# A change to a kernel

A Trainium2 kernel in raw Bass. Each change is traced through the code before it is run; then its result is given, and at the end why.

## The inputs

From the reference program:

~~~python
D_MODEL = 1024
BATCH = 1
SEQ = 512
DEPTH = 2
DEEPNORM_ALPHA = (2 * DEPTH) ** 0.25
DEEPNORM_BETA = (8 * DEPTH) ** -0.25
LN_EPS = 1e-5
CONV_CH = D_MODEL
CONV_WIDTH = 31
SSM_INNER = D_MODEL
SSM_HEAD_DIM = 64
SSM_HEADS = SSM_INNER // SSM_HEAD_DIM
SSM_GROUPS = 2
SSM_HPG = SSM_HEADS // SSM_GROUPS
SSM_STATE = 128
SSM_CONV = 4
SSM_CHUNK = 128
SSM_XBC = SSM_INNER + 2 * SSM_GROUPS * SSM_STATE
EVEN_IN = 2 * CONV_CH + SSM_INNER + SSM_XBC + SSM_HEADS
EVEN_MIX = CONV_CH + SSM_INNER
GLA_HEADS = 4
GLA_DK_TOTAL = D_MODEL // 2
GLA_DV_TOTAL = D_MODEL
GLA_DK = GLA_DK_TOTAL // GLA_HEADS
GLA_DV = GLA_DV_TOTAL // GLA_HEADS
GLA_RANK = 16
GLA_TAU = 16.0
GLA_CHUNK = 64
ODD_IN = 2 * GLA_DK_TOTAL + 2 * GLA_DV_TOTAL + GLA_RANK
MEM_LEN = 256
XA_HEADS = 4
XA_HEAD_DIM = D_MODEL // XA_HEADS
D_FF = 4 * D_MODEL
N_EVEN = (DEPTH + 1) // 2
N_ODD = DEPTH // 2
DEPTH_2 = 1
HEAD_DIM = 64
BLOCK = 128
RMS_EPS = 1e-6
SUBLN_EPS = 1e-5
A_HEADS = 4
B_HEADS = 8
B_KV_HEADS = 2
def setup_inputs(seed=0):
    out = dict(first_inputs(seed))
    for name, value in second_inputs(seed + 1).items():
        if name != "x":
            out[name + "_2"] = value
    return out
def setup_inputs(seed=0):
    import zlib
    import numpy as np
    out = dict(_drawn_inputs(seed))
    spreads = {}
    factors = {'even_conv_b': 8.0,
     'even_conv_ln_g': 8.0,
     'even_conv_ln_b': 8.0,
     'even_ssm_conv_b': 8.0,
     'even_d_skip': 8.0,
     'even_ssm_norm_g': 8.0,
     'odd_b_gate': 5.228,
     'odd_head_norm_g': 8.0,
     'b_forget_2': 8.0,
     'lambda_q1_2': 8.0,
     'lambda_k1_2': 6.87,
     'lambda_q2_2': 5.862,
     'lambda_k2_2': 4.373,
     'subln_gain_2': 4.721,
     'sinks_2': 6.835}
    for name, (base, spread) in spreads.items():
        noise = np.random.default_rng([zlib.crc32(name.encode()), seed]).standard_normal(out[name].shape)
        drawn = base * np.exp(spread * noise) if base else spread * noise
        out[name] = __import__('jax').numpy.asarray(drawn.astype(out[name].dtype))
    for name, factor in factors.items():
        out[name] = (out[name] * factor).astype(out[name].dtype)
    return out
~~~

## The kernel

This version passes the check below. Parts that the changes do not touch are left out, as marked.

~~~python
from contextlib import ExitStack
import concourse.bass as bass
from concourse import mybir
F32 = mybir.dt.float32
F32R = mybir.dt.float32r
ALU = mybir.AluOpType
ACT = mybir.ActivationFunctionType
AX = mybir.AxisListType
P = 128
T = 512
TT = T // P
D = 1024
KC = D // P
PANEL = 256
# ... lines 15 to 18 left out
CONV_W = 31
SSM_W = 4
SH = 16
# ... lines 22 to 26 left out
GH = 4
GV = 256
RAW_SLOTS = 2
W_SLOTS = 4
FM, TM, TM_MEM, FM_MEM, UP = "fm", "tm", "tm_mem", "fm_mem", "up"
RMA, RMB = "rows_a", "rows_b"
P1, P2, P5, P7, P6, P4, P3 = PRODUCTS = ("a11 b11", "a12 b21", "s1 t1", "s3 t3", "s2 t2", "a22 t4", "s4 b22")
LOADED_QUARTER = {P1: (0, 0), P2: (512, 0), P5: (0, 0), P7: (0, 512), P3: (512, 512)}
SUMMED_WEIGHT = {P5: 0, P7: 1, P6: 2, P4: 3}
QUARTERED = 3
MLP_PANELS = 4 + len(PRODUCTS)
def weight_plan():
    plan = []
    def add(stage, weight, row, cols, kind):
        for c in cols:
            plan.append((stage, weight, row, c, kind))
    def rows(stage, weight, row, at=0, halves=2):
        for c in range(at, at + 512 * halves, 512):
            add(stage, weight, row, [c], RMA)
            add(stage, weight, row + 512, [c], RMB)
# ... lines 47 to 56 left out
    def mlp(i):
        for q in range(4):
            add(f"mlp{i}", f"mlp_w1{i}", 0, range(q * D, (q + 1) * D, PANEL), FM)
            if q < QUARTERED:
                for kind in PRODUCTS:
                    row, col = LOADED_QUARTER.get(kind, (0, None))
# ... lines 63 to 75 left out
    add("xv1b", "xa_w_v1", 0, [2 * PANEL, 3 * PANEL], TM_MEM)
    attention(1)
# ... lines 78 to 98 stand in the diff
    rows("w_o", "w_o_2", 0)
    return plan
PLAN = weight_plan()
NPANEL = len(PLAN)
FIRST_PANEL = {}
for _n, _p in enumerate(PLAN):
# ... lines 105 to 112 stand in the diff
SHIFT_W = T + 28
CHUNK0, _c = [], 0
for _n, _p in enumerate(PLAN):
# ... lines 116 to 118 left out
    CHUNK0.append(_c)
    _c += panel_chunks(_p)
# ... lines 121 to 128 stand in the diff
RAW_AT, LOADS, _ring = [], [], 0
for _n, _p in enumerate(PLAN):
    if _p[4] in (P7, P3):
# ... lines 132 to 134 left out
    elif _p[4] in (P6, P4):
        RAW_AT.append(RAW_AT[_n - 4])
    else:
# ... lines 138 to 144 stand in the diff
def free_at(n):
    kind = PLAN[n][4]
# ... lines 147 to 157 left out
def stage_chunk(name):
    return CHUNK0[FIRST_PANEL[name]]
# ... lines 160 to 233 left out
for _g, _name, _n in PARAMS:
# ... lines 235 to 237 left out
def stage_end_chunk(name):
    last = max(n for n, p in enumerate(PLAN) if p[0] == name)
    return CHUNK0[last] + panel_chunks(PLAN[last])
# ... lines 241 to 243 left out
for _name, _n in Y_FILLS:
# ... lines 245 to 250 left out
VG_SUMS = ["s1", "s2", "s3", "s4"]
# ... lines 252 to 254 left out
def build(nc, w, out):
    with ExitStack() as ctx:
# ... lines 257 to 263 left out
        w_hi = sb("w_hi", [P, W_SLOTS, KC, P], F32R)
        w_lo = sb("w_lo", [P, W_SLOTS, KC, P], F32R)
        def shared(name, shape, dt, at):
            return nc.alloc_sbuf_tensor_at(name, shape, dt, offset=at)
        x_at = nc.sbuf_base
        x_hi = sb("x_hi", [P, KC, T], F32R)
        x_lo = sb("x_lo", [P, KC, T], F32R)
        y_hi = sb("y_hi", [P, KC, T], F32R)
        y_lo = sb("y_lo", [P, KC, T], F32R)
# ... lines 273 to 278 stand in the diff
        work = sb("work", [P, WN])
        assert nc.sbuf_base == work_at + 4 * WN
# ... lines 281 to 294 left out
        fold8 = sb("fold8", [16, 8])
        row16 = sb("row16", [P, 3, SH])
        cst = sb("cst", [P, 4])
        mxs = sb("mxs", [P, 3, 4])
        rs = sb("rs", [P, 3, 4])
        sm = sb("sm", [P, 20, SH])
# ... lines 301 to 311 left out
        w_hi_ready, w_lo_ready = sem("w_hi_ready"), sem("w_lo_ready")
        chunk_done = sem("chunk_done")
        chunk_free = [sem(f"chunk_free{i}") for i in range(GEMM_BANKS)]
        aux_done = sem("aux_done")
        aux_free = [sem(f"aux_free{i}") for i in range(AUX_BANKS)]
        pieces_used = sem("pieces_used")
# ... lines 318 to 330 left out
        S = {n: sem(n) for n in names}
        block = ctx.enter_context(nc.Block())
        def area(at, *shape):
            n = 1
            for s in shape:
                n *= s
            v = work[:, at:at + n]
            if len(shape) == 2:
                v = v.rearrange("p (a b) -> p a b", b=shape[1])
            elif len(shape) == 3:
                v = v.rearrange("p (a b c) -> p a b c", b=shape[1], c=shape[2])
            return v
# ... lines 343 to 390 left out
        GB = area(12288, T)
# ... lines 392 to 396 left out
        QK = area(0, KC, T)
        BV = area(4096, TT, T)
        VT = QK[:, 5, :]
        BG = area(6144, TT, T)
# ... lines 401 to 412 left out
        YT = area(12288, TT, T)
        EX = area(14336, 2, 2, T)
        PT = area(16384, 2, T)
# ... lines 416 to 421 stand in the diff
        def unit_slot(b, u):
# ... lines 423 to 435 left out
        def raw_value(n):
            return 16 * sum(2 if PLAN[m][4] == UP or PLAN[m][0] == "conv_in" else 4 if PLAN[m][1] == "w_in_2q" else 1
                            for m in LOADS[:LOADS.index(n) + 1] if RAW_AT[m] == RAW_AT[n])
        def raw_panel(n):
# ... lines 440 to 446 stand in the diff
            return QUARTERS[:, s - RAW_B12, :] if s >= RAW_B12 else raw[:, s, :, :].rearrange("p k n -> p (k n)")
        def hidden_part(name):
            j = 2 * (int(name[-1]) - 1)
            row, col = dict(a12=(4, 0), a22=(4, PANEL), a2=(4, 0), s1=(0, PANEL), s2=(0, 0), s4=(4, 0))[name[:-2]]
# ... lines 451 to 481 left out
        def vg_operand(name):
            k, tok = dict(a11=(0, 0), a12=(4, 0), a21=(0, 1), a22=(4, 1), s1=(0, 0), s2=(4, 0), s3=(0, 1), s4=(4, 1))[name]
            hi, lo = (x_hi, x_lo) if name[0] == "a" else (y_hi, y_lo)
            v = (slice(None), slice(k, k + 4), slice(tok * PANEL, tok * PANEL + PANEL))
            return hi[v], lo[v]
        def chunk_end(n):
            return CHUNK0[n] + panel_chunks(PLAN[n])
        def piece(tile, s):
            return tile[:, s % W_SLOTS, :, :].rearrange("p k n -> p (k n)")
        def raw_piece(n, j):
            return raw_row(n)[:, 1024 * j:1024 * j + 1024]
        def wait_chunk(eng, c):
            eng.wait_ge(chunk_done, c + 1)
            return psum[c % GEMM_BANKS]
        def wait_aux(eng, key):
            eng.wait_ge(aux_done, AUX[key] + 1)
            return paux[AUX[key] % AUX_BANKS]
        def chunk_read(eng, c):
            eng.wait_ge(chunk_free[c % GEMM_BANKS], c // GEMM_BANKS + 1)
        def aux_read(eng, *key):
            eng.wait_ge(aux_free[AUX[key] % AUX_BANKS], AUX[key] // AUX_BANKS + 1)
        def free_chunk(ins, c):
            ins.then_inc(chunk_free[c % GEMM_BANKS], 1)
        def free_aux(ins, key):
            ins.then_inc(aux_free[AUX[key] % AUX_BANKS], 1)
        @block.sync
        def _(sp):
            def load(n):
                stage, name, row, col, kind = PLAN[n]
                s = RAW_AT[n]
                before = [m for m in LOADS[:LOADS.index(n)] if RAW_AT[m] == s]
# ... lines 513 to 519 stand in the diff
                        chunk_read(sp, stage_end_chunk("xk1b") - 1)
                    else:
                        sp.wait_ge(aux_done, AUX[("xpv", 1, 2 * XH - 1)] + 1)
# ... lines 523 to 537 left out
                if stage == "conv_in":
                    for half in range(2):
                        src = w[name][0:D, half * D + col:half * D + col + P].rearrange("(k p) n -> p k n", p=P)
                        sp.dma_start(raw[:, s, :, half * P:half * P + P], src).then_inc(raw_loaded[s], 16)
# ... lines 542 to 593 left out
        def _(pool):
            steps = [0]
            def step(ins):
                steps[0] += 1
                ins.then_inc(pool_step, 1)
                pool.wait_ge(pool_step, steps[0])
# ... lines 600 to 670 left out
            pool.wait_ge(w_lo_ready, 2 * (unit_panel(0, QUARTERED - 1) + len(PRODUCTS)))
# ... lines 672 to 681 left out
            step(pool.affine_select(out=RB[:, 0:P], in_=RB[:, 0:P], compare_op=ALU.is_ge, fill=NEG, base=-1,
                                    pattern=[[1, P]], channel_multiplier=-1))
# ... lines 684 to 689 stand in the diff
            at = dict(panel=0, chunk=0, aux=0, gate=0, mem=0, dst=None)
            def next_chunk():
                c = at["chunk"]
                if c >= GEMM_BANKS:
                    pe.wait_ge(chunk_free[c % GEMM_BANKS], c // GEMM_BANKS)
                at["chunk"] += 1
                return psum[c % GEMM_BANKS]
            def next_aux(*key):
                a = at["aux"]
                assert AUX_PLAN[a] == key, (AUX_PLAN[a], key)
                if a >= AUX_BANKS:
                    pe.wait_ge(aux_free[a % AUX_BANKS], a // AUX_BANKS)
                at["aux"] += 1
                return paux[a % AUX_BANKS]
            def w_ready(upto):
                pe.wait_ge(w_lo_ready, upto)
            def product3(dst, a_hi, a_lo, b_hi, b_lo, first, last):
                pe.matmul(dst, a_hi, b_hi, start=first, stop=False)
                pe.matmul(dst, a_hi, b_lo, start=False, stop=False)
                return pe.matmul(dst, a_lo, b_hi, start=False, stop=last)
            def gemm(stage, hi, lo, ready=None, panels=None, wide=None):
# ... lines 711 to 933 left out
            def summed_columns(dst, rows, fold):
                return pe.matmul(dst, rows, fold, start=True, stop=True)
# ... lines 936 to 1141 left out
                def values(hd):
                    aux_read(pe, name, "T", hd, 0)
                    aux_read(pe, name, "T", hd, 1)
                    pe.wait_ge(S["part_lo"], 8 * i + MEMORY_PARTS.index(("v", hd)) + 1)
                    for j in (2 * hd, 2 * hd + 1):
                        dst, cols = next_aux("xpv", i, j), slice(j % 2 * P, j % 2 * P + P)
                        for m in range(2):
                            p = 2 * (hd % 2) + m
                            ins = product3(dst[:, :], VM_HI[hd][:, m, cols], VM_LO[hd][:, m, cols], PTX_HI[:, p, :],
                                           PTX_LO[:, p, :], m == 0, m == 1)
                        ins.then_inc(aux_done, 1)
# ... lines 1153 to 1394 left out
            def values_by_tokens(stage):
                n = at["panel"]
                for t in range(TT):
                    tok = slice(t * P, (t + 1) * P)
                    dst = next_chunk()
                    for k in range(KC):
# ... lines 1401 to 1407 left out
                        if t == TT - 1 and k % 2 and k < KC - 1:
                            ins.then_inc(pieces_used, 1)
                        if k == 4 and t + 1 < TT:
# ... lines 1411 to 1419 stand in the diff
                for m in range(2):
                    a = 64 * m
                    pe.matmul(next_aux("A", "S", u, m)[:, 0:(t + 1) * P], QK[a:a + 64, hd, t * P:(t + 1) * P],
                              QK[a:a + 64, 4 + hd, 0:(t + 1) * P], start=True, stop=True).then_inc(aux_done, 1)
            def turns_a(u, dst, g):
                row = unit_pair("a", u)[:, 0, :]
# ... lines 1426 to 1428 left out
            def values_a(u, dst):
                hd, t = u
                e = UNIT[("A", u)] % 2
                for kt in range(t + 1):
                    ins = pe.matmul(dst[:, 0:P], PT[:, e, kt * P:(kt + 1) * P], BV[:, kt, hd * P:(hd + 1) * P],
                                    start=(kt == 0), stop=(kt == t))
# ... lines 1435 to 1450 stand in the diff
                    a = 64 * g
                    lo_key = max(t - 1, 0) * P
                    off = P if t == 0 else 0
                    pe.matmul(next_aux("B", "S", u, g)[:, off:256], QK[a:a + 64, j, t * P:(t + 1) * P],
                              QK[a:a + 64, 4, lo_key:(t + 1) * P], start=True, stop=True).then_inc(aux_done, 1)
            def turns_b(u, dst, _):
                row = unit_row("b", u)
                for g in range(2):
                    for kk in range(1 if u[1] == 0 else 0, 2):
                        s = slice(g * 256 + kk * P, g * 256 + (kk + 1) * P)
                        ins = turn(dst[:, s], row[:, s])
                return ins
# ... lines 1463 to 1468 stand in the diff
                        ins = pe.matmul(dst[:, g * 64:(g + 1) * 64], PT[:, e, s],
                                        BV[:, t - 1 + kk, g * 64:(g + 1) * 64],
                                        start=(kk == (1 if t == 0 else 0)), stop=(kk == 1))
                return ins
# ... lines 1473 to 1507 stand in the diff
                for s in range(t + 1):
# ... lines 1509 to 1511 left out
            def scores_c(u):
                pr, t = u
                for g in range(2):
                    a = 64 * g
                    pe.matmul(next_aux("C", "S", u, g)[:, 0:(t + 1) * P], QK[a:a + 64, pr, t * P:(t + 1) * P],
                              QK[a:a + 64, 4 + pr, 0:(t + 1) * P], start=True, stop=True).then_inc(aux_done, 1)
# ... lines 1518 to 1547 left out
        def _(act):
            at = dict(step=0, split=0, gate=0, ln=0, sq=0, high=0)
            def step(ins):
                at["step"] += 1
                ins.then_inc(act_step, 1)
                act.wait_ge(act_step, at["step"])
            def product_done(n):
                i, q = (0 if PLAN[n][0] == "mlp0" else 1), quarter_unit(n) % QUARTERED
                if q == QUARTERED - 1:
                    act.wait_ge(aux_done, AUX[("held", i, 1 + 2 * (PLAN[n][4] == P6))] + 1)
                else:
                    act.wait_ge(pieces_used, ROW_PIECES[n] + 2)
            def split_chunk():
                s = at["split"]
                if s < 2 * NPANEL:
                    n = s // 2
                    if PLAN[n][4] in SUMMED_WEIGHT:
                        act.wait_ge(S["weight_sum"], 64 * quarter_unit(n) + 16 * SUMMED_WEIGHT[PLAN[n][4]] + 16)
                    else:
                        act.wait_ge(raw_loaded[RAW_AT[n]], 16 if s == 0 else raw_value(n))
                    if s >= W_SLOTS:
                        done = (s - W_SLOTS) // 2
                        if PLAN[done][4] in (FM, FM_MEM):
                            act.wait_ge(chunk_done, CHUNK0[done] + (s % 2) + 1)
                        elif PLAN[done][4] == UP:
                            act.wait_ge(chunk_done, CHUNK0[done] + 2 * (s % 2) + 2)
                        elif PLAN[done][4] == RMA:
                            act.wait_ge(pieces_used, ROW_PIECES[done] + s % 2 + 1)
                        elif PLAN[done][4] == RMB and s % 2 == 0:
# ... lines 1577 to 1583 stand in the diff
                    if PLAN[n][4] in (RMA, RMB) or PLAN[n][4] in PRODUCTS:
                        act.activation(piece(w_hi, s), raw_piece(n, s % 2), ACT.Copy).then_inc(w_hi_ready, 1)
# ... lines 1586 to 1590 left out
            def split_to(panel):
                while at["split"] < min(2 * panel + 2, 2 * NPANEL):
                    split_chunk()
# ... lines 1594 to 1598 left out
            def rows_split(stage, base=0, half=0, normed=0):
                split_chunks(2 * (FIRST_PANEL[stage] + base + 2 * half) + (7 - normed if half else 7))
            def operand_hi(dst, src, done, scale=1.0):
                act.activation(dst, src, ACT.Identity, scale=scale).then_inc(done, 1)
# ... lines 1603 to 1613 left out
            def logs():
                act.preload_act_table_set("natural_log_exp_and_others")
# ... lines 1616 to 2263 left out
            for t in range(TT):
# ... lines 2265 to 2267 left out
                if t == TT - 2:
                    split_to(FIRST_PANEL["qk_a"])
# ... lines 2270 to 2327 stand in the diff
                    bank = wait_chunk(act, c)
# ... lines 2329 to 2350 stand in the diff
                def exps(u):
# ... lines 2352 to 2365 left out
                def square_unit(n):
                    hd, t = us[n]
                    aux_read(act, "A", "PV", us[n])
                    col = t * 4 + hd
                    act.activation(PT[:, UNIT[("A", us[n])] % 2, 0:P], YT[:, t, hd * P:(hd + 1) * P], ACT.Square,
                                   accum_out=sm[:, 8, col:col + 1]).then_inc(S["y_squared"], 1)
                    act.wait_ge(S["y_squared"], n + 1)
                first = FIRST_PANEL[f"gm_{b}"]
                def gate_rows(upto):
                    while at["gate"] < upto:
# ... lines 2376 to 2386 stand in the diff
                        if f < KC - 1:
# ... lines 2388 to 2393 left out
                for n, u in enumerate(us):
# ... lines 2395 to 2401 left out
                    elif b == "b":
                        lo = P if u[1] == 0 else 0
# ... lines 2404 to 2470 left out
        def _(dve):
            at = dict(step=0, split=0, prod=0, tap=0, ln=0, sq=0, hr=0, xh=0, yh=0, ph=0, lh=0, ws=0, hsum=0, hlow=0)
            def step(ins):
                at["step"] += 1
                ins.then_inc(dve_step, 1)
                dve.wait_ge(dve_step, at["step"])
# ... lines 2477 to 2492 left out
            def split_to(panel):
                while at["split"] < min(2 * panel + 2, 2 * NPANEL):
                    split_chunk()
# ... lines 2496 to 2546 left out
            def rows_split(stage, base=0, half=0, normed=0):
                split_chunks(2 * (FIRST_PANEL[stage] + base + 2 * half) + (7 - normed if half else 7))
# ... lines 2549 to 2612 left out
            def over(v, n):
                return v.unsqueeze(1).broadcast_to([P, n, v.shape[1]])
# ... lines 2615 to 3286 left out
            filled_columns("m1", "xv1b", FIRST_PANEL["xq1"])
# ... lines 3288 to 3308 stand in the diff
                elif i == 1:
                    v = VG_PLAIN["s3"]
                    low("s1")
                    step(dve.tensor_tensor(v, h11, h21, ALU.subtract))
                    step(dve.tensor_tensor(v, v, l11, ALU.add))
                    dve.tensor_tensor(v, v, l21, ALU.subtract).then_inc(S["vg_sum"], 1)
# ... lines 3315 to 3327 stand in the diff
                    for t in range(2):
                        bank = wait_chunk(dve, chunk_of(kind, t))
                        ins = dve.tensor_tensor(v[:, t, :], v[:, t, :], bank[:, :], sign)
                        if last:
                            free_chunk(ins, chunk_of(kind, t))
                        else:
                            at["step"] += 1
                            ins.then_inc(dve_step, 1)
# ... lines 3336 to 3371 stand in the diff
            step(dve.tensor_tensor(prod, lq[:, :, 0, :], lq[:, :, 1, :], ALU.mult))
# ... lines 3373 to 3376 left out
            step(dve.tensor_scalar(lam[:, 3:4], par_col("subln_gain_2"), 0.8, None, ALU.mult))
# ... lines 3378 to 3392 stand in the diff
                    aux_read(dve, "cc")
                    step(dve.tensor_scalar(R[:, 0:P], R[:, 384:512], NEG / 10, NEG, ALU.is_le, ALU.mult))
                def maxima(u):
# ... lines 3396 to 3407 left out
                    elif b == "b":
                        row = unit_row(b, u)
# ... lines 3410 to 3421 left out
                    else:
# ... lines 3423 to 3429 left out
                        last = EX[:, e, :, n - P:n]
# ... lines 3431 to 3449 left out
                def values(u, last):
                    hd, t = u
                    e = unit_slot(b, u)
                    bank = wait_aux(dve, (B, "PV", u))
                    if b == "a":
                        ins = dve.tensor_scalar(YT[:, t, hd * P:(hd + 1) * P], bank[:, 0:P], rs[:, e, 2:3], None,
                                                ALU.mult)
                    elif b == "b":
# ... lines 3458 to 3469 stand in the diff
                        dve.engine_nop().then_inc(S["y_tm_ready"], 1)
                def gated(n):
# ... lines 3472 to 3475 left out
                    dve.tensor_tensor(YT[:, t, s], YT[:, t, s], BG[:, t, s], ALU.mult).then_inc(dve_step, 1)
# ... lines 3477 to 3574 left out
        elif n in ("ln_g", "ln_b", "final_gain_2"):
# ... lines 3576 to 3588 left out
~~~

## The check

Each version is built for the chip and then run in the instruction-level simulator with its race detector on. The run must end, and the outputs must be finite and agree with the reference within bounds. A version can fail by a data race, a semaphore race, a deadlock, NaN or inf, wrong values, a read of memory that it has not written, or a refusal by the build. The simulator fills memory that was never written with NaN and refuses most reads of bytes that still belong to an earlier tile. The race detector takes semaphore waits and drains, with what follows from them, as order. Queue order serves between TensorE's matmuls and transposes, except in the row-tile case below; on another engine it does not order a compute instruction's write after an earlier compute instruction's read, whatever the distance. It also counts as data races, when nothing orders them, two engines on one PSUM bank and 32-partition quadrant, reads included; two matmuls from different row tiles of one tiling mode into one bank and quadrant; and two Pool instructions in which different Q7 cores both read or both write the same 16 partitions, the cores being counted from each operand's start partition. A wait on an engine's compute instruction covers its earlier compute instructions. Most reads of SBUF or PSUM bytes last written under another tensor's name are refused, padding included.

## Change 1, to the kernel above

~~~diff
--- before.py
+++ after.py
@@ -78,21 +78,21 @@
     mlp(1)
     base = dict(a=0, b=2048, c=3328, gm=5384)
     for n, b in enumerate("abc"):
+        def blocks(stage, first, second):
+            for kind in PRODUCTS:
+                row, col = LOADED_QUARTER.get(kind, (0, None))
+                add(stage, "w_in_2", row, [{0: first, 512: second, None: None}[col]], kind)
         if b == "b":
+            add("kv_b", "w_in_2", 0, [base["b"] + 512], "kv")
             add("qk_b", "w_in_2q", 0, [base["b"], base["b"] + PANEL], FM)
-            add("kv_b", "w_in_2", 0, [base["b"] + 512], "kv")
-            rows("g_b", "w_in_2", 0, base["b"] + 768, 1)
         else:
             if b == "a":
                 rows("v_a", "w_in_2", 0, base[b] + D, 1)
             add(f"qk_{b}", "w_in_2", 0, range(base[b], base[b] + D, PANEL), FM)
-            g = base[b] + D + 512 + (8 if b == "c" else 0)
             if b == "a":
-                rows("g_a", "w_in_2", 0, g, 1)
+                blocks("gg_a", base["a"] + D + 512, base["b"] + 768)
             else:
-                for kind in PRODUCTS:
-                    row, col = LOADED_QUARTER.get(kind, (0, None))
-                    add("vg_c", "w_in_2", row, [{0: base[b] + D, 512: g, None: None}[col]], kind)
+                blocks("vg_c", base["c"] + D, base["c"] + D + 512 + 8)
         g = base["gm"] + n * D
         add(f"gm_{b}", "w_in_2", 0, range(g, g + D, PANEL), FM)
         add(f"up_{b}", f"w_up_{b}_2", 0, [0, 512], UP)
@@ -105,8 +105,9 @@
     FIRST_PANEL.setdefault(_p[0], _n)
 CHUNKS = {FM: 2, TM: 2, FM_MEM: 2, TM_MEM: 1, UP: 4, "kv": 2, RMA: 0, RMB: 4,
           P1: 0, P2: 2, P5: 2, P7: 2, P6: 0, P4: 2, P3: 2}
+BLOCK_STAGES = dict(a="gg_a", c="vg_c")
 def panel_chunks(p):
-    return 2 if p[0] == "vg_c" and p[4] in (P1, P6) else CHUNKS[p[4]]
+    return 2 if p[0] in BLOCK_STAGES.values() and p[4] in (P1, P6) else CHUNKS[p[4]]
 DVE_BLOCKS = 6
 CONV_STEPS = DVE_BLOCKS // 2 * (CONV_W - 1)
 SHIFTS = 4
@@ -121,8 +122,8 @@
 ROW_PIECES, _r = [], 0
 for _n, _p in enumerate(PLAN):
     ROW_PIECES.append(_r)
-    _r += 1 if _p[0] == "vg_c" else {RMA: 2, RMB: 1, P1: 2, P2: 1, P5: 1, P7: 1, P6: 2, P4: 1, P3: 1}.get(_p[4], 0)
-    if _p[4] in (P1, P6) and _p[0] != "vg_c":
+    _r += 1 if _p[0] in BLOCK_STAGES.values() else {RMA: 2, RMB: 1, P1: 2, P2: 1, P5: 1, P7: 1, P6: 2, P4: 1, P3: 1}.get(_p[4], 0)
+    if _p[4] in (P1, P6) and _p[0] not in BLOCK_STAGES.values():
         _q = sum(1 for p in PLAN[:_n + 1] if p[4] == P1) % QUARTERED
         _r -= _q == 0
 RAW_B12, RAW_B22, RAW_T1 = RAW_SLOTS, RAW_SLOTS + 1, RAW_SLOTS + 2
@@ -138,7 +139,7 @@
         RAW_AT.append(_ring % RAW_SLOTS)
         _ring += 1
     if _p[4] in (P5, P7, P3):
-        _early = LOADS.index(_n - PRODUCTS.index(_p[4]) - (2 if _p[0] == "vg_c" else 3))
+        _early = LOADS.index(_n - PRODUCTS.index(_p[4]) - (2 if _p[0] in BLOCK_STAGES.values() else 3))
         LOADS.insert(_early + 1 + (P5, P7, P3).index(_p[4]), _n)
     elif _p[3] is not None:
         LOADS.append(_n)
@@ -273,6 +274,7 @@
         assert nc.sbuf_base == x_at + 4 * 4 * KC * T
         x_plain = shared("x_plain", [P, 2, KC, T], F32, x_at)
         y_plain = shared("y_plain", [P, KC * T], F32, x_at + 3 * 4 * KC * T)
+        gates_b = shared("gates_b", [P, TT, T], F32, x_at + (2 * KC + 4) * 4 * T)
         h = sb("h", [P, TT, D])
         WN = 18432
         work_at = nc.sbuf_base
@@ -416,6 +418,8 @@
         GATE = h[:, :, :].rearrange("p a b -> p (a b)").rearrange("p (k n) -> p k n", n=T)
         VG_QUARTERS = h[:, :, :].rearrange("p a b -> p (a b)").rearrange("p (a b) -> p a b", b=2 * D)
         VG_PLAIN = dict(s1=area(14336, 4, PANEL), s2=area(15360, 4, PANEL), s3=area(16384, 4, PANEL), s4=area(14336, 4, PANEL))
+        GATES_OF = dict(a=BG, b=gates_b, c=BG)
+        BLOCK_RESULTS = dict(a=(BG, area(8192, TT, T)), c=(BV, BG))
         NC = area(17408, T)
         RB = area(17408, 2 * P)
         R = area(17920, T)
@@ -440,7 +444,7 @@
             return raw[:, RAW_AT[n], :, :]
         def raw_row(n):
             s = RAW_AT[n]
-            if PLAN[n][0] == "vg_c" and s >= RAW_B12:
+            if PLAN[n][0] in BLOCK_STAGES.values() and s >= RAW_B12:
                 return area(12288, 2 * D) if s == RAW_T1 else VG_QUARTERS[:, s - RAW_B12, :]
             if s == RAW_T1:
                 return T1
@@ -513,7 +517,9 @@
                 if before:
                     sp.wait_ge(w_lo_ready, free_at(before[-1]))
                 if kind in (P5, P7, P3) and not (before and PLAN[before[-1]][0] == stage):
-                    if stage == "vg_c":
+                    if stage == "gg_a":
+                        sp.wait_ge(S["spilled"], 16)
+                    elif stage == "vg_c":
                         sp.wait_ge(S["merged_ready"], KC)
                         sp.wait_ge(aux_done, AUX[("Bt", 3)] + 1)
                     elif stage == "mlp0":
@@ -684,6 +690,7 @@
             pool.drain().then_inc(consts_ready, 1)
             for q in range(QUARTERED):
                 weight_sums(unit_panel(1, q))
+            weight_sums(FIRST_PANEL["gg_a"])
             weight_sums(FIRST_PANEL["vg_c"])
         @block.tensor
         def _(pe):
@@ -1411,9 +1418,33 @@
                             turn_tokens(t + 1)
                     ins.then_inc(chunk_done, 1)
                 at["panel"] = n + 2
+            def block_products(b, following={}):
+                n0, before = at["panel"], 4 * "ac".index(b)
+                for kind in PRODUCTS:
+                    n = n0 + PRODUCTS.index(kind)
+                    assert PLAN[n][0] == BLOCK_STAGES[b] and PLAN[n][4] == kind
+                    hi, lo = vg_operand(kind.split()[0])
+                    dst = [next_chunk() for _ in range(2)]
+                    if kind[0] == "s":
+                        pe.wait_ge(S["vg_low"], before + VG_SUMS.index(kind.split()[0]) + 1)
+                    for j in range(2):
+                        w_ready(2 * n + j + 1)
+                        for t in range(2):
+                            for kk in range(2):
+                                k = 2 * j + kk
+                                cols, tok = slice(512 * kk, 512 * kk + 512), slice(t * P, (t + 1) * P)
+                                ins = product3(dst[t][:, :], hi[:, k, tok], lo[:, k, tok], piece(w_hi, 2 * n + j)[:, cols],
+                                               piece(w_lo, 2 * n + j)[:, cols], k == 0, k == 3)
+                            if j == 1:
+                                ins.then_inc(chunk_done, 1)
+                            elif t == 1:
+                                ins.then_inc(pieces_used, 1)
+                    if kind in following:
+                        following[kind]()
+                at["panel"] = n0 + len(PRODUCTS)
             values_by_tokens("v_a")
             gemm("qk_a", x_hi, x_lo)
-            gemm_rows("g_a", x_hi, x_lo, halves=1)
+            block_products("a")
             chunk_read(pe, stage_end_chunk("qk_a") - 1)
             def scores_a(u):
                 hd, t = u
@@ -1435,16 +1466,15 @@
                 return ins
             units("a", [(hd, t) for hd in range(4) for t in range(TT)], scores_a, turns_a, values_a)
             turned_output("At", "a", 0)
+            gemm("kv_b", x_hi, x_lo)
             gemm("qk_b", x_hi, x_lo)
-            gemm("kv_b", x_hi, x_lo)
             def turned_values():
                 chunk_read(pe, stage_end_chunk("kv_b") - 1)
                 dst = next_aux("vb")
                 for t in range(TT):
                     ins = turn(dst[:, t * P:(t + 1) * P], VT[:, t * P:(t + 1) * P])
                 ins.then_inc(aux_done, 1)
-            gemm_rows("g_b", x_hi, x_lo, halves=1, between=turned_values)
-            aux_read(pe, "vb")
+            turned_values()
             def scores_b(u):
                 j, t = u
                 for g in range(2):
@@ -1463,6 +1493,8 @@
             def values_b(u, dst):
                 j, t = u
                 e = UNIT[("B", u)] % 2
+                if u == (0, 0):
+                    aux_read(pe, "vb")
                 for g in range(2):
                     for kk in range(1 if t == 0 else 0, 2):
                         s = slice(g * 256 + kk * P, g * 256 + (kk + 1) * P)
@@ -1473,35 +1505,15 @@
             units("b", [(hd, t) for hd in range(4) for t in range(TT)], scores_b, turns_b, values_b)
             turned_output("Bt", "b", 1)
             gemm("qk_c", x_hi, x_lo)
+            def forget_rows():
+                aux_read(pe, "fc_rows")
+                dst = next_aux("fc")
+                for t in range(TT):
+                    ins = summed_columns(dst[:, 8 * t:8 * t + 8], NC[0:16, t * P:(t + 1) * P], fold8[:, :])
+                ins.then_inc(aux_done, 1)
             small_rows("fc_rows", 2, 8)
-            n0 = at["panel"]
-            for kind in PRODUCTS:
-                n = n0 + PRODUCTS.index(kind)
-                assert PLAN[n][0] == "vg_c" and PLAN[n][4] == kind
-                hi, lo = vg_operand(kind.split()[0])
-                dst = [next_chunk() for _ in range(2)]
-                if kind[0] == "s":
-                    pe.wait_ge(S["vg_low"], VG_SUMS.index(kind.split()[0]) + 1)
-                for j in range(2):
-                    w_ready(2 * n + j + 1)
-                    for t in range(2):
-                        for kk in range(2):
-                            k = 2 * j + kk
-                            cols, tok = slice(512 * kk, 512 * kk + 512), slice(t * P, (t + 1) * P)
-                            ins = product3(dst[t][:, :], hi[:, k, tok], lo[:, k, tok], piece(w_hi, 2 * n + j)[:, cols],
-                                           piece(w_lo, 2 * n + j)[:, cols], k == 0, k == 3)
-                        if j == 1:
-                            ins.then_inc(chunk_done, 1)
-                        elif t == 1:
-                            ins.then_inc(pieces_used, 1)
-                if kind == P2:
-                    aux_read(pe, "fc_rows")
-                    dst = next_aux("fc")
-                    for t in range(TT):
-                        ins = summed_columns(dst[:, 8 * t:8 * t + 8], NC[0:16, t * P:(t + 1) * P], fold8[:, :])
-                    ins.then_inc(aux_done, 1)
-            at["panel"] = n0 + len(PRODUCTS)
-            chunk_read(pe, CHUNK0[n0 + PRODUCTS.index(P4)] + 1)
+            block_products("c", {P2: forget_rows})
+            chunk_read(pe, CHUNK0[FIRST_PANEL["vg_c"] + PRODUCTS.index(P4)] + 1)
             pe.wait_ge(S["log_ready"], GH + 1)
             dst = next_aux("cc")
             for t in range(TT):
@@ -1577,7 +1589,7 @@
                             act.wait_ge(pieces_used, ROW_PIECES[done] + 1)
                         elif PLAN[done][4] in PRODUCTS and s % 2 == 0:
                             act.wait_ge(pieces_used, ROW_PIECES[done] + 1)
-                        elif PLAN[done][4] in (P1, P6) and PLAN[done][0] != "vg_c":
+                        elif PLAN[done][4] in (P1, P6) and PLAN[done][0] not in BLOCK_STAGES.values():
                             product_done(done)
                         else:
                             act.wait_ge(chunk_done, chunk_end(done))
@@ -2270,58 +2282,62 @@
             act.dma_start(h_spill, h[:, :, :].rearrange("p a b -> p (a b)")).then_inc(S["spilled"], 16)
             act.wait_ge(S["lam_sum"], 1)
             act.activation(lam[:, 0:2], lam[:, 0:2], ACT.Exp).then_inc(S["lam_ready"], 1)
-            vg = FIRST_PANEL["vg_c"]
-            def vg_negate(kind):
-                n = vg + PRODUCTS.index(kind)
+            def vg_negate(b, kind):
+                n = FIRST_PANEL[BLOCK_STAGES[b]] + PRODUCTS.index(kind)
                 act.wait_ge(raw_loaded[RAW_AT[n]], raw_value(n))
                 for half in range(2):
                     if kind == P2:
                         act.wait_ge(w_lo_ready, 2 * n + half + 1)
                     act.activation(raw_piece(n, half), raw_piece(n, half), ACT.Copy, scale=-1.0).then_inc(S["negated"], 1)
-            def values_gates_c():
+            def block_results(b):
+                vg, before = FIRST_PANEL[BLOCK_STAGES[b]], 2 * "ac".index(b)
+                first, second = BLOCK_RESULTS[b]
                 def chunk_of(kind, t):
                     return CHUNK0[vg + PRODUCTS.index(kind)] + t
+                def gate_out(t):
+                    v = second[:, t, :]
+                    act.activation(GATES_OF["b"][:, t, :] if b == "a" else v, v, ACT.Silu)
                 split_chunks(2 * vg + 4)
                 for t in range(2):
                     bank = wait_chunk(act, chunk_of(P1, t))
-                    act.activation(BV[:, t, :], bank[:, :], ACT.Copy)
-                    act.activation(BG[:, t, :], bank[:, :], ACT.Copy)
-                    free_chunk(act.activation(BV[:, 2 + t, :], bank[:, :], ACT.Copy), chunk_of(P1, t))
+                    act.activation(first[:, t, :], bank[:, :], ACT.Copy)
+                    act.activation(second[:, t, :], bank[:, :], ACT.Copy)
+                    free_chunk(act.activation(first[:, 2 + t, :], bank[:, :], ACT.Copy), chunk_of(P1, t))
                 split_chunks(2 * vg + 6)
-                vg_negate(P2)
+                vg_negate(b, P2)
                 split_chunks(2 * vg + 8)
-                logs()
-                act.wait_ge(S["c_abs"], 1)
-                step(act.activation(sm[:, 12:14, :], sm[:, 12:14, :], ACT.Exp, scale=-1.0))
-                act.activation(sm[:, 12:14, :], sm[:, 12:14, :], ACT.Ln, bias=1.0).then_inc(S["c_soft"], 1)
+                if b == "c":
+                    logs()
+                    act.wait_ge(S["c_abs"], 1)
+                    step(act.activation(sm[:, 12:14, :], sm[:, 12:14, :], ACT.Exp, scale=-1.0))
+                    act.activation(sm[:, 12:14, :], sm[:, 12:14, :], ACT.Ln, bias=1.0).then_inc(S["c_soft"], 1)
+                else:
+                    for t in range(2):
+                        chunk_read(act, chunk_of(P2, t))
+                        act.activation(first[:, t, :], first[:, t, :], ACT.Silu)
                 split_chunks(2 * vg + 10)
                 for t in range(2):
                     bank = wait_chunk(act, chunk_of(P7, t))
-                    act.activation(BG[:, 2 + t, :], bank[:, :], ACT.Copy).then_inc(S["vg_copied"], 1)
+                    act.activation(second[:, 2 + t, :], bank[:, :], ACT.Copy).then_inc(S["vg_copied"], 1)
                 split_chunks(2 * vg + 14)
-                for t in range(2):
-                    act.wait_ge(S["vg_gate"], t + 1)
-                    act.activation(BG[:, 2 + t, :], BG[:, 2 + t, :], ACT.Silu)
+                if b == "c":
+                    for t in range(2):
+                        act.wait_ge(S["vg_gate"], before + t + 1)
+                        gate_out(2 + t)
                 split_chunks(2 * vg + 18)
+                if b == "a":
+                    for t in range(2):
+                        chunk_read(act, chunk_of(P4, t))
+                        act.activation(first[:, 2 + t, :], first[:, 2 + t, :], ACT.Silu)
+                    chunk_read(act, chunk_of(P3, 1))
+                    for t in range(2):
+                        act.wait_ge(S["vg_gate"], before + t + 1)
+                        gate_out(2 + t)
                 for t in range(2):
                     chunk_read(act, chunk_of(P3, t))
-                    act.activation(BG[:, t, :], BG[:, t, :], ACT.Silu)
+                    gate_out(t)
             for n_, b in enumerate("abc"):
                 scale = 1.0 / 8
-                for j in range(4 if b == "b" else KC):
-                    if j % 2 == 0:
-                        split_to(FIRST_PANEL[f"qk_{b}"] + j // 2 + 1)
-                    c = stage_chunk(f"qk_{b}") + j
-                    bank = wait_chunk(act, c)
-                    free_chunk(act.activation(QK[:, j, :], bank[:, :], ACT.Copy, scale=scale if j < 4 else 1.0), c)
-                    if b == "c" and j == 1:
-                        wait_chunk(act, stage_end_chunk("up_b") - 1)
-                    if b == "c" and 1 <= j < 5:
-                        name = VG_SUMS[j - 1]
-                        act.wait_ge(S["vg_sum"], j)
-                        act.activation(vg_operand(name)[0], VG_PLAIN[name], ACT.Copy).then_inc(S["vg_high"], 1)
-                    if b == "c" and j == 5:
-                        vg_negate(P7)
                 if b == "b":
                     split_to(FIRST_PANEL["kv_b"] + 1)
                     c = stage_chunk("kv_b")
@@ -2329,22 +2345,29 @@
                     free_chunk(act.activation(QK[:, 4, :], bank[:, :], ACT.Copy), c)
                     bank = wait_chunk(act, c + 1)
                     free_chunk(act.activation(VT, bank[:, :], ACT.Copy), c + 1)
+                for j in range(4 if b == "b" else KC):
+                    if j % 2 == 0:
+                        split_to(FIRST_PANEL[f"qk_{b}"] + j // 2 + 1)
+                    c = stage_chunk(f"qk_{b}") + j
+                    bank = wait_chunk(act, c)
+                    free_chunk(act.activation(QK[:, j, :], bank[:, :], ACT.Copy, scale=scale if j < 4 else 1.0), c)
+                    if b != "b" and j == 1:
+                        wait_chunk(act, stage_end_chunk("up_b" if b == "c" else "mlp1") - 1)
+                    if b != "b" and 1 <= j < 5:
+                        name = VG_SUMS[j - 1]
+                        act.wait_ge(S["vg_sum"], 4 * "ac".index(b) + j)
+                        act.activation(vg_operand(name)[0], VG_PLAIN[name], ACT.Copy).then_inc(S["vg_high"], 1)
+                    if b != "b" and j == 5:
+                        vg_negate(b, P7)
                 if b == "c":
                     bank = wait_aux(act, ("fc_rows",))
                     free_aux(act.activation(NC[0:16, :], bank[0:16, :], ACT.Copy), ("fc_rows",))
-                    values_gates_c()
-                for stage, dst, func in ((f"v_{b}", BV, ACT.Copy), (f"g_{b}", BG, ACT.Silu)):
-                    if stage not in FIRST_PANEL or stage == "v_a":
-                        continue
-                    rows_split(stage)
-                    if stage == "g_b":
-                        bank = wait_aux(act, ("vb",))
-                        free_aux(act.activation(BV[:, :, 0:P], bank[:, :].rearrange("p (t n) -> p t n", n=P),
-                                                ACT.Copy), ("vb",))
-                    for t in range(TT):
-                        c = stage_chunk(stage) + t
-                        bank = wait_chunk(act, c)
-                        free_chunk(act.activation(dst[:, t, :], bank[:, :], func), c)
+                if b != "b":
+                    block_results(b)
+                else:
+                    bank = wait_aux(act, ("vb",))
+                    free_aux(act.activation(BV[:, :, 0:P], bank[:, :].rearrange("p (t n) -> p t n", n=P),
+                                            ACT.Copy), ("vb",))
                 logs()
                 us = [(hd, t) for hd in range(4) for t in range(TT)]
                 B = b.upper()
@@ -2376,11 +2399,12 @@
                         f = at["gate"]
                         if f == 0 and b == "a":
                             act.wait_ge(S["spilled"], 16)
+                            act.wait_ge(w_lo_ready, 2 * (FIRST_PANEL["gg_a"] + len(PRODUCTS)))
                         elif f == 0:
                             chunk_read(act, CHUNK0[FIRST_PANEL[f"up_{'abc'[n_ - 1]}"]] + 7)
                             if n_ == 2:
                                 act.wait_ge(S["merged_ready"], KC)
-                                act.wait_ge(w_lo_ready, 2 * (vg + len(PRODUCTS)))
+                                act.wait_ge(w_lo_ready, 2 * (FIRST_PANEL["vg_c"] + len(PRODUCTS)))
                         c = stage_chunk(f"gm_{b}") + f
                         bank = wait_chunk(act, c)
                         free_chunk(act.activation(GATE[:, f, :], bank[:, :], ACT.Copy), c)
@@ -3288,21 +3312,21 @@
             cross_attention(1)
             small_split(8)
             mlp(1)
-            vg = FIRST_PANEL["vg_c"]
-            def vg_sums(i):
+            def vg_sums(b, i):
+                before = 4 * "ac".index(b)
                 def plain(name):
                     return [v.bitcast(F32) for v in vg_operand(name)]
                 (h11, l11), (h12, l12), (h21, l21), (h22, l22) = (plain(v) for v in ("a11", "a12", "a21", "a22"))
                 def low(name):
                     hi, lo = vg_operand(name)
-                    dve.wait_ge(S["vg_high"], VG_SUMS.index(name) + 1)
+                    dve.wait_ge(S["vg_high"], before + VG_SUMS.index(name) + 1)
                     dve.tensor_tensor(lo, VG_PLAIN[name], hi.bitcast(F32), ALU.subtract).then_inc(S["vg_low"], 1)
                 if i == 0:
                     v = VG_PLAIN["s1"]
                     step(dve.tensor_tensor(v, h21, h22, ALU.add))
                     step(dve.tensor_tensor(v, v, l21, ALU.add))
                     dve.tensor_tensor(v, v, l22, ALU.add).then_inc(S["vg_sum"], 1)
-                    dve.wait_ge(S["vg_sum"], 1)
+                    dve.wait_ge(S["vg_sum"], before + 1)
                     v2 = VG_PLAIN["s2"]
                     step(dve.tensor_tensor(v2, v, h11, ALU.subtract))
                     dve.tensor_tensor(v2, v2, l11, ALU.subtract).then_inc(S["vg_sum"], 1)
@@ -3315,13 +3339,26 @@
                     low("s2")
                 elif i == 2:
                     v = VG_PLAIN["s4"]
-                    dve.wait_ge(S["vg_low"], 1)
+                    dve.wait_ge(S["vg_low"], before + 1)
                     step(dve.tensor_tensor(v, h12, VG_PLAIN["s2"], ALU.subtract))
                     dve.tensor_tensor(v, v, l12, ALU.add).then_inc(S["vg_sum"], 1)
                     low("s3")
                 else:
                     low("s4")
-            def values_gates_c():
+            z = sm[:, 0:4, 0:8]
+            zabs = sm[:, 12:14, :].rearrange("p a b -> p (a b)").rearrange("p (a b) -> p a b", b=8)
+            def forget_gates():
+                bank = wait_aux(dve, ("fc",))
+                free_aux(dve.tensor_tensor(z, bank[:, 0:32].rearrange("p (a b) -> p a b", b=8),
+                                           over(row16[:, 0, 0:8], 4), ALU.add), ("fc",))
+                aux_read(dve, "fc")
+                dve.scalar_tensor_tensor(zabs, z, -1.0, z, ALU.mult, ALU.max).then_inc(S["c_abs"], 1)
+            def forget_logs():
+                dve.wait_ge(S["c_soft"], 1)
+                dve.scalar_tensor_tensor(z, z, 0.0, zabs, ALU.min, ALU.subtract).then_inc(S["log_ready"], 1)
+            def block_results(b):
+                vg, before = FIRST_PANEL[BLOCK_STAGES[b]], 2 * "ac".index(b)
+                first, second = BLOCK_RESULTS[b]
                 def chunk_of(kind, t):
                     return CHUNK0[vg + PRODUCTS.index(kind)] + t
                 def rows(kind, v, sign=ALU.add, last=True):
@@ -3336,36 +3373,31 @@
                 split_chunks(2 * vg + 6)
                 chunk_read(dve, chunk_of(P1, 0))
                 chunk_read(dve, chunk_of(P1, 1))
-                rows(P2, BV[:, 0:2, :])
+                rows(P2, first[:, 0:2, :])
                 split_chunks(2 * vg + 8)
-                bank = wait_aux(dve, ("fc",))
-                z = sm[:, 0:4, 0:8]
-                zabs = sm[:, 12:14, :].rearrange("p a b -> p (a b)").rearrange("p (a b) -> p a b", b=8)
-                free_aux(dve.tensor_tensor(z, bank[:, 0:32].rearrange("p (a b) -> p a b", b=8),
-                                           over(row16[:, 0, 0:8], 4), ALU.add), ("fc",))
-                aux_read(dve, "fc")
-                dve.scalar_tensor_tensor(zabs, z, -1.0, z, ALU.mult, ALU.max).then_inc(S["c_abs"], 1)
-                rows(P5, BG[:, 0:2, :], ALU.subtract)
+                if b == "c":
+                    forget_gates()
+                rows(P5, second[:, 0:2, :], ALU.subtract)
                 split_chunks(2 * vg + 10)
-                dve.wait_ge(S["c_soft"], 1)
-                dve.scalar_tensor_tensor(z, z, 0.0, zabs, ALU.min, ALU.subtract).then_inc(S["log_ready"], 1)
-                dve.wait_ge(S["vg_copied"], 2)
-                rows(P7, BV[:, 2:4, :])
+                if b == "c":
+                    forget_logs()
+                dve.wait_ge(S["vg_copied"], before + 2)
+                rows(P7, first[:, 2:4, :])
                 split_chunks(2 * vg + 12)
                 chunk_read(dve, chunk_of(P7, 0))
                 chunk_read(dve, chunk_of(P7, 1))
-                rows(P6, BV[:, 2:4, :], last=False)
+                rows(P6, first[:, 2:4, :], last=False)
                 chunk_read(dve, chunk_of(P5, 0))
                 chunk_read(dve, chunk_of(P5, 1))
-                rows(P6, BG[:, 0:2, :])
+                rows(P6, second[:, 0:2, :])
                 for t in range(2):
                     chunk_read(dve, chunk_of(P6, t))
-                    dve.tensor_tensor(BG[:, 2 + t, :], BG[:, 2 + t, :], BG[:, t, :], ALU.add).then_inc(S["vg_gate"], 1)
+                    dve.tensor_tensor(second[:, 2 + t, :], second[:, 2 + t, :], second[:, t, :], ALU.add).then_inc(S["vg_gate"], 1)
                 split_chunks(2 * vg + 14)
                 dve.wait_ge(dve_step, at["step"])
-                rows(P4, BV[:, 2:4, :], ALU.subtract)
+                rows(P4, first[:, 2:4, :], ALU.subtract)
                 split_chunks(2 * vg + 16)
-                rows(P3, BG[:, 0:2, :])
+                rows(P3, second[:, 0:2, :])
             dve.wait_ge(S["lam_loaded"], 16 * 6)
             lq = LAMB[:, 0:256].rearrange("p (a b c) -> p a b c", a=2, b=2)
             prod = LAMB[:, 256:384].rearrange("p (a b) -> p a b", a=2)
@@ -3378,15 +3410,16 @@
             dve.wait_ge(consts_ready, 2)
             for n_, b in enumerate("abc"):
                 B = b.upper()
-                for stage in (f"qk_{b}", f"kv_{b}", "" if b == "a" else f"v_{b}", f"g_{b}"):
+                for stage in (f"kv_{b}", f"qk_{b}"):
                     if stage in FIRST_PANEL:
                         for n in range(FIRST_PANEL[stage], len(PLAN)):
                             if PLAN[n][0] == stage:
                                 split_to(n + 1)
-                                if stage == "qk_c":
-                                    vg_sums(n - FIRST_PANEL["qk_c"])
+                                if stage in ("qk_a", "qk_c"):
+                                    vg_sums(b, n - FIRST_PANEL[stage])
+                if b != "b":
+                    block_results(b)
                 if b == "c":
-                    values_gates_c()
                     bank = wait_aux(dve, ("cc",))
                     free_aux(dve.tensor_copy(sm[:, 4:8, 0:8], bank[:, 0:32].rearrange("p (a b) -> p a b", b=8)),
                              ("cc",))
@@ -3458,12 +3491,12 @@
                         for g in range(2):
                             s = slice(256 * g + 64 * hd, 256 * g + 64 * hd + 64)
                             ins = dve.scalar_tensor_tensor(YT[:, t, s], bank[:, 64 * g:64 * g + 64],
-                                                           rs[:, e, 2 + g:3 + g], BG[:, t, s], ALU.mult, ALU.mult)
+                                                           rs[:, e, 2 + g:3 + g], GATES_OF[b][:, t, s], ALU.mult, ALU.mult)
                     else:
                         for g in range(2):
                             s = slice(128 * hd + 64 * g, 128 * hd + 64 * g + 64)
                             ins = dve.scalar_tensor_tensor(YT[:, t, s], bank[:, 64 * g:64 * g + 64],
-                                                           rs[:, e, 2 + g:3 + g], BG[:, t, s], ALU.mult, ALU.mult)
+                                                           rs[:, e, 2 + g:3 + g], GATES_OF[b][:, t, s], ALU.mult, ALU.mult)
                     free_aux(ins, (B, "PV", u))
                     if last and b != "a":
                         aux_read(dve, B, "PV", u)
~~~

### Trace

1. Hunks in order.
   - Plan: `g_a` and `g_b` fuse into a seven-product stage `gg_a`, and `kv_b` moves ahead of `qk_b`.
   - `BLOCK_STAGES` enters `panel_chunks`, `ROW_PIECES` and the early-load rule.
   - `gates_b` aliases bytes from `x_at`. `GATES_OF` and `BLOCK_RESULTS` add work columns 8192 to 10240.
   - `raw_row` serves both stages. SP waits on `spilled` for `gg_a`. Pool runs one more `weight_sums`.
   - PE: `block_products`, `kv_b` before `qk_b`, `turned_values()` called directly, and `aux_read(pe, "vb")` moved into `values_b`.
   - ACT: `vg_negate(b, ...)`, `block_results`, kv evacuation before qk evacuation, and a `w_lo_ready` wait for gates in a.
   - DVE: `vg_sums(b, i)`, `block_results`, the stage order, and `GATES_OF[b]` as operand.

2. Extent of `gates_b`. The offset is (16+4)*2048 = 40960 bytes. `x_hi` and `x_lo` take 32768, so it starts at `y_hi[:,4]` and its 8192 bytes end with `y_hi[:,7]`. Operands s2 and s4 live there. Does ACT write it while PE reads s4? In a, every `gate_out` follows `chunk_read(act, chunk_of(P3, 1))` or is issued after that wait. P3 is the last product, so all PE reads of s2 and s4 are complete. All four rows are written under the name `gates_b` before b reads them.

3. Reuse of `y_hi[4:8]` in c. ACT writes s2 only after `wait_chunk(act, stage_end_chunk("up_b") - 1)`. `up_b` consumes output turned from YT, so DVE's reads of `gates_b` came earlier. Closed by that wait.

4. Counts. In a, `vg_sum` goes 1 to 4 and in c 5 to 8, with `before` = 0 and 4. `vg_copied` and `vg_gate` use 0 and 2. P1 and P6 give two chunks each through `panel_chunks`, matching `dst = [next_chunk() for _ in range(2)]`. One `pieces_used` per panel matches `ROW_PIECES` of 1. The counts agree.

5. Block arithmetic in a. first[0:2] = P1+P2 and first[2:4] = P1+P7+P6-P4. second[0:2] = P1-P5+P6+P3 and second[2:4] = P7+(P1-P5+P6). The signs match c. First is g_a in BG, second is g_b, silu'd into `gates_b`.

6. Does `rows(P3, second[:, 0:2, :])` overtake DVE's own `vg_gate` read of `second[:, t, :]`? In c ACT waits on `vg_gate` before splitting beyond 2vg+14, but in a that wait stands after `split_chunks(2 * vg + 18)`. PE's P3 calls `w_ready(2 * (vg+6) + 2)` = 2vg+14, an increment DVE makes after `vg_gate`. A wait on it covers the earlier read, and DVE then waits for P3's chunk. Ordered by another path.

7. Does ACT in a block itself? Its split 2vg+17 waits for P3's chunks. P3 needs `w_lo_ready` 2vg+14, `vg_low` 4 and banks freed by DVE. DVE needs `vg_copied` 2 and `w_hi`, both already given. No cycle.

8. `vg_sums("a", 0)` reads x_hi and x_lo soon after they are made. DVE passes `step(dve.tensor_tensor(prod, ...))` first, whose wait covers its own x_lo writes. ACT's `w_hi_ready` for the `qk_a` splits follows its x_hi writes. The y_hi writes wait for mlp1's end. Work columns 8192 to 12288 and the earlier use of 12288 to 17408 rest partly on left-out lines.

9. GATE in h. ACT waits for `w_lo_ready` = 2*(gg_a+7) before overwriting the quarters, and SP fills them only after `spilled`. These close.

10. PE entering b. Before: `gemm("qk_b")`, `gemm("kv_b")`, `gemm_rows("g_b", between=turned_values)`, `aux_read(pe, "vb")`, then the units. ACT freed "vb" after evacuating all qk_b and kv_b chunks, so that wait covered QK. Even `chunk_read(pe, stage_end_chunk("kv_b") - 1)` covered the qk_b copies, since kv_b was evacuated last.

11. After: kv_b is computed and evacuated first. ACT's order is QK[:,4], VT, then QK[:,0..3], then vb. The retained `chunk_read(pe, stage_end_chunk("kv_b") - 1)` proves only QK[:,4] and VT. The `aux_read(pe, "vb")` now stands in `values_b` at u == (0, 0), behind `scores_b((0, 0))`.

12. What orders `scores_b((0, 0))`, g = 0, which reads `QK[0:64, 0, 0:128]`, after ACT's `activation(QK[:, 0, :], ...)` for qk_b chunk 0?
    - Chunk frees: `next_chunk` in qk_b waits for older bank users only.
    - Weights: ACT at j = 0 calls `split_to(FIRST_PANEL["qk_b"] + 1)`, whose bound 2*panel+2 includes both qk_b panels. Both are split before the j = 0 copy, so PE's `w_ready` for qk_b proves nothing about it.
    - Aux banks: `next_aux("B", "S", (0,0), 0)` is the slot directly after "vb". With two or more aux banks it waits for a slot older than vb, from At. The second, g = 1, could wait on vb with two banks, but g = 0 is already issued.
    - No other wait is printed in `scores_b`.

13. Could `units` hold such a wait? Its lines are left out. Branch a has an explicit `chunk_read(pe, stage_end_chunk("qk_a") - 1)` before its units, and c reads P4's chunk after its qk evacuation. Both supply the wait from outside, and b now has none for qk_b. PE finishes qk_b's last matmul and four turns and may then read QK while ACT is copying four 512-column banks.

14. Consequence. The stale bytes would be branch a's QK, same tensor and finite, so the uninitialised-read check would not speak first. The unordered ACT write against the PE read is what a race detector names.

15. Weighing. The gate alias, counters and block products close. The reordering of kv_b and qk_b with the moved vb wait leaves the first score matmul of b reading QK[:,0] with no printed wait after its writer. The forecast is a data race on SBUF between ACT's qk_b evacuation and PE's `scores_b`, subject to what the unseen `units` does.

Verdict before the run: it fails with a data race (chance of passing: 15 in 100).

### Result

The version failed with a data race.

~~~text
RaceCondition: Single-core race (core 0)
READ(work) without proper synchronization with prior op WRITE(work) which is Activation instruction #1400, but this READ is only synchronized with Activation instructions through #1399.
Prior Instruction I-16231 : ACT Activation wait:S[chunk_done]>=327 out=[dt.float32@work_set:[[18432, 128], [1, 512]]] in=[dt.float32@gemm2_set:[[512, 128], [1, 512]], 0, 0.125, 0] func=ActivationFunctionType.Copy  update:S[chunk_free2]++1
Current Instruction I-11228 :  PE Matmult wait:S[aux_free0]>=83 out=[dt.float32@aux0_set+128:[[512, 128], [1, 128]]] in=[dt.float32@work_set+2048:[[18432, 64], [1, 128]], dt.float32@work_set:[[18432, 64], [1, 128]]] start_tensor_calc=True stop_tensor_calc=True tile_size=(64, 128) tile_position=(0, 0)  update:S[aux_done]++1
~~~

## Trying a fix

Step 12 found it. Activation #1400, scale 0.125 after `chunk_done` 327, writes `QK[:, 0, :]`; I-11228 is `scores_b((0, 0))`, g = 0, reading work at 0 and 2048. PE needs a wait on the last `qk_b` copy, which covers the three before it.

~~~diff
--- before.py
+++ after.py
@@ -1476,4 +1476,5 @@
                 ins.then_inc(aux_done, 1)
             turned_values()
+            chunk_read(pe, stage_end_chunk("qk_b") - 1)
             def scores_b(u):
                 j, t = u
~~~

ACT frees the last `qk_b` chunk after all four copies, so every score matmul of b follows them; `QK[:, 4, :]` was already covered by the `kv_b` wait. ACT reaches that free without needing anything from PE beyond `qk_b`, so no cycle arises, and no count changes. `values_b` still waits for "vb" before reading `BV`, which also orders DVE's reads of `gates_b`. The main risk is a later fault hidden behind this one, in left-out lines or in c. Chance of passing: 82 in 100.

The patched version passed the check.

The run confirms that the missing wait was the fault; the patched version was not run on a chip. The patch cures it and keeps the new stage order. It is wider than the first unit needs: of the four copies its score matmuls read only the first, so "PE needs a wait on the last `qk_b` copy" asks for more than that unit needs. The three later copies can no longer overlap that unit's score matmuls; by the printed lines `chunk_read(pe, stage_chunk("qk_b") + j)` in `scores_b` would still allow it.

## Why change 1 failed

The deciding rule is that PE and ACT are ordered only through semaphores; the Trainium skill's architecture page calls unsynchronised access to shared memory a real hazard. Before the change, ACT evacuated `qk_b` ahead of `kv_b`, so the retained `kv_b` chunk read and the later "vb" wait both covered all of b's QK. A chip could multiply stale q values; not run.

The trace in hindsight. The forecast was right, and by the real cause. Steps 10 to 12 decided it, and they hold. Step 12 rests partly on the left-out body of `gemm`, and step 13 left `units` open; the message settles that doubt, since the read had no order after the copy. Step 8 rests partly on left-out lines about the work area. The pass of the patched version, which differs from the failing one only by the added wait, raises nothing in the simulator against the `gates_b` alias, the counters or the block products closed in steps 2 to 9. Step 14's account of stale, finite branch-a bytes is not run.

To carry over. When a change swaps the order in which two stages are evacuated or moves a wait later, list every buffer that the retained or moved wait used to cover by the old order, and find for each a wait, kept or new, that still orders its write before its first reader.
